# A change to a kernel

A Trainium2 kernel in Tile. Each change is traced through the code before it is run; then its result is given, and at the end why.

## The inputs

From the reference program:

~~~python
D_MODEL = 1024
BATCH = 1
SEQ = 256
DEPTH = 2
MEM_LEN = 256
N_EVEN = (DEPTH + 1) // 2
N_ODD = DEPTH // 2
MIX_WIDTH = D_MODEL
A_WIDTH = MIX_WIDTH // 2
A_CONV = 3
B_WIDTH = MIX_WIDTH - A_WIDTH
POOL_WINDOWS = (2, 4, 8, 16)
B_GROUP = B_WIDTH // len(POOL_WINDOWS)
IN_COLS = 3 * A_WIDTH + B_WIDTH
C_CONV = 31
XATTN_HEADS = 4
XATTN_HEAD_DIM = D_MODEL // XATTN_HEADS
D_FF = ((8 * D_MODEL // 3 + 255) // 256) * 256
N_EXPERTS = 8
TOP_K = 2
D_FF_EXPERT = 7 * D_MODEL // 2
EPS = 1e-6
HEAD_DIM = 64
ROPE_DIM = HEAD_DIM // 4
ROPE_THETA = 500000.0
NORM_EPS = 1e-6
NEG_INF = -1e30
FORCE_SCORE = 1e6
MOBA_HEADS = D_MODEL // (2 * HEAD_DIM)
MOBA_BLOCK = 256
MOBA_TOPK = 3
MOBA_QCHUNK = 32
DIFF_HEADS = D_MODEL // (4 * HEAD_DIM)
DIFF_VDIM = 2 * HEAD_DIM
DIFF_QCHUNK = 128
MOBA_W = MOBA_HEADS * HEAD_DIM
DIFF_QK_W = DIFF_HEADS * 2 * HEAD_DIM
DIFF_V_W = DIFF_HEADS * DIFF_VDIM
EVEN_IN = 3 * MOBA_W + 2 * DIFF_QK_W + DIFF_V_W
EVEN_MIX = MOBA_W + DIFF_V_W
def setup_inputs(seed=0):
    out = dict(first_inputs(seed))
    for name, value in second_inputs(seed + 1).items():
        if name != "x":
            out[name + "_2"] = value
    return out
def setup_inputs(seed=0):
    import zlib
    import numpy as np
    out = dict(_drawn_inputs(seed))
    spreads = {}
    factors = {'ev_pool_scale': 3.487,
     'od_ln_g': 2.895,
     'od_ln_b': 3.144,
     'xa_norm': 8.0,
     'xa_norm_mem': 3.671,
     'norm1_g_2': 8.0,
     'norm2_g_2': 4.464,
     'final_g_2': 8.281,
     'ev_lambda_2': 8.0,
     'ev_subln_g_2': 8.0,
     'od_cmp_pos_2': 5.312,
     'od_cmp_b1_2': 52.304,
     'od_cmp_b2_2': 64.0,
     'moe_bg_2': 8.0,
     'moe_be_2': 8.0}
    for name, (base, spread) in spreads.items():
        noise = np.random.default_rng([zlib.crc32(name.encode()), seed]).standard_normal(out[name].shape)
        drawn = base * np.exp(spread * noise) if base else spread * noise
        out[name] = jnp.asarray(drawn.astype(out[name].dtype))
    for name, factor in factors.items():
        out[name] = (out[name] * factor).astype(out[name].dtype)
    return out
~~~

## The kernel

This version passes the check below. Parts that the changes do not touch are left out, as marked.

~~~python
import math
from collections import deque
from contextlib import ExitStack
import numpy as np
import concourse.bass as bass
import concourse.tile as tile
from concourse import mybir
from concourse.bass import ds
from concourse._compat import with_exitstack
F32 = mybir.dt.float32
F32R = mybir.dt.float32r
I32 = mybir.dt.int32
U32 = mybir.dt.uint32
AF = mybir.ActivationFunctionType
OP = mybir.AluOpType
AX = mybir.AxisListType
D = 1024
S = 256
KC = D // 128
# ... lines 20 to 23 left out
FF1 = 2816
FFE = 3584
NE1 = 8
# ... lines 27 to 32 stand in the diff
C_W = C_MEAN + 128
def shape_constants():
    c = np.zeros((128, C_W), np.float32)
    p = np.arange(128)[:, None]
    f = np.arange(128)[None, :]
    c[:, C_ID:C_ID + 128] = p == f
# ... lines 39 to 41 left out
    c[:, C_MASK:C_MASK + 128] = np.where(f <= p, 0.0, NEG)
    c[:, C_IOTA:C_IOTA + 128] = f
    inv = np.float32(500000.0) ** (-np.arange(0, 16, 2, dtype=np.float32) / np.float32(16))
    for t in range(2):
# ... lines 46 to 48 left out
        end = np.arange(NCMP)[None, :] * 16 + 31
# ... lines 50 to 61 left out
class Stream:
# ... lines 63 to 66 left out
        self.tiles = {}
        self.split = {}
        self.lp = 0
# ... lines 70 to 74 left out
        self.late = deque()
    def add(self, name, ap, shape, kind="split", fn=None):
# ... lines 77 to 83 left out
    def load_to(self, i):
        while self.lp <= min(i, len(self.raws) - 1):
            name, ap, shape, kind, fn = self.raws[self.lp]
# ... lines 87 to 98 left out
    def split_to(self, s):
        k = self.k
        while self.sp <= min(s, len(self.subs) - 1):
            i, j = self.subs[self.sp]
            name, ap, shape, kind, fn = self.raws[i]
# ... lines 104 to 132 left out
    def take(self, name):
        while self.kind(self.cp) == "ada":
            self.split_to(self.cp)
            self.cp += 1
        i, _ = self.subs[self.cp]
        assert self.raws[i][0] == name, (self.raws[i][0], name)
        t, n = self.cp, self.ahead
        while n and t + 1 < len(self.subs):
            t += 1
            n -= self.kind(t) != "ada"
        self.split_to(t)
        self.cp += 1
        if self.k.hook:
            self.k.hook()
        while self.late and self.late[0][0] <= self.cp:
            self.late.popleft()[1]()
        if self.raws[i][3] == "raw":
            return self.tiles.pop(i)
        return self.split.pop(self.cp - 1)
    def defer(self, n, fn):
        self.late.append((self.cp + n, fn))
class Kern:
    NS = 14
# ... lines 156 to 158 left out
    def __init__(self, ctx, tc, A, cst_ap, out, dbg=None, stop=None):
        self.ctx, self.tc, self.A, self.out = ctx, tc, A, out
# ... lines 161 to 163 left out
        self.sb = ctx.enter_context(tc.tile_pool(name="sb", bufs=1))
        self.pp = ctx.enter_context(tc.tile_pool(name="pp", bufs=1, space=bass.MemoryType.PSUM))
        ctx.enter_context(tc.manual_schedule())
        self.W = Stream(self)
        self.cst_ap = cst_ap
        self.flip = 0
    def big(self, name, dt=F32):
        return self.sb.tile([128, 2048], dt, name=name, tag="S8", bufs=self.NS)
    def mid(self, name, shape, dt=F32):
        n = int(np.prod(shape[1:]))
        assert n <= 1152
        t = self.sb.tile([128, 1152], dt, name=name, tag="m4", bufs=self.NM)
        return self.shaped(t, shape)
# ... lines 177 to 186 left out
    def half(self, name, shape, dt=F32):
        return self.shaped(self.sb.tile([128, 512], dt, name=name, tag="m2", bufs=self.N2), shape)
    def small(self, name, shape, dt=F32):
        n = int(np.prod(shape[1:]))
        if n > 32:
            return self.half(name, shape, dt)
        return self.sb.tile(shape, dt, name=name, tag=f"s{n}", bufs=7)
    def ps(self, name="ps"):
        return self.pp.tile([128, 512], F32, name=name, tag="ps", bufs=4)
    def acc(self):
        return self.pp.tile([128, 512], F32, name="acc", tag="acc", bufs=4)
    def mark(self, name):
        if MARKS is not None:
            MARKS.append((name, int(self.nc.get_next_instruction_name().split('-')[-1])))
# ... lines 201 to 203 left out
    def mm(self, out, lhsT, rhs, start, stop, **kw):
        self.nc.tensor.matmul(out, lhsT, rhs, start=start, stop=stop, **kw)
# ... lines 206 to 209 left out
    def tr(self, out, in_, n=128):
        self.nc.tensor.transpose(out, in_, self.cst[:n, C_ID:C_ID + n])
    def evac(self, out, in_):
        self.flip ^= 1
        if self.flip:
            self.nc.scalar.copy(out, in_)
        else:
            self.nc.vector.tensor_copy(out, in_)
    def hilo(self, hi, lo, src):
        self.nc.scalar.copy(hi, src)
        self.nc.vector.tensor_sub(lo, src, hi.bitcast(F32))
    def rsqrt(self, ss, n, w):
        nc = self.nc
        m = self.small("rs_m", [128, w])
        nc.vector.tensor_scalar(m, ss, 1.0 / n, EPS, op0=OP.mult, op1=OP.add)
        y = self.small("rs_y", [128, w])
        u = self.small("rs_u", [128, w])
        nc.vector.tensor_scalar(u.bitcast(I32), m.bitcast(I32), 1, None, op0=OP.logical_shift_right)
        nc.vector.tensor_scalar(y.bitcast(I32), u.bitcast(I32), -1.0, float(0x5F3759DF), op0=OP.mult, op1=OP.add)
        for _ in range(3):
            nc.vector.scalar_tensor_tensor(u, y, -0.5, y, op0=OP.mult, op1=OP.mult)
            nc.vector.tensor_tensor(u, u, m, op=OP.mult)
            nc.vector.scalar_tensor_tensor(y, u, 1.5, y, op0=OP.add, op1=OP.mult)
        return y
# ... lines 234 to 248 left out
        for _ in range(3):
# ... lines 250 to 257 left out
    def chn(self, name, dt=F32):
        return self.big(name, dt).rearrange("p (c s) -> p c s", c=KC)
# ... lines 260 to 284 left out
        for c2 in range(KC // 2):
# ... lines 286 to 294 left out
    def add_in(self, name, ap, off, ld, c0, n=512):
# ... lines 296 to 301 left out
    def add_out(self, name, ap, off, k0, nk):
        for k in range(k0, k0 + nk, 2):
            self.W.add(name, rap(ap, off + k * 128 * D, [[D, 128], [128 * D, 2], [1, D]]), (2, D))
# ... lines 305 to 321 left out
    def proj_tok(self, name, x, nt=2):
        banks = [self.ps("pk") for _ in range(nt)]
        k = 0
        while k < KC:
            w = self.W.take(name)
            for kk in range(w[0].shape[1]):
                for t in range(nt):
                    self.mm3(banks[t], [v[:, k, t * 128:(t + 1) * 128] for v in x],
                             [v[:, kk] for v in w], k == 0, k == KC - 1)
                k += 1
        return banks
    def out_begin(self, nt=2):
        return [[self.acc() for _ in range(2)] for _ in range(nt)]
    def out_chunk(self, name, acc, y, first, last):
        w = self.W.take(name)
        for t in range(len(acc)):
            for h in range(2):
                self.mm3(acc[t][h], [v[:, t * 128:(t + 1) * 128] for v in y],
                         [v[:, 0, h * 512:(h + 1) * 512] for v in w], first, last)
    def add_res(self, h, acc, gate=None):
# ... lines 342 to 351 left out
        nc, A = self.nc, self.A
# ... lines 353 to 363 left out
            self.cst = self.sb.tile([128, C_W], F32, name="cst")
# ... lines 365 to 384 left out
        rt, r, at = self.row_tiles[gi]
        p = self.ps("vc")
# ... lines 387 to 391 left out
    def plan(self):
        A, W = self.A, self.W
        add_in, add_out = self.add_in, self.add_out
# ... lines 395 to 411 left out
        for i in range(7):
# ... lines 413 to 418 left out
            if i > 0:
                add_out("ffn_d", A["ev_ffn_down"], 0, 4 * (i - 1), 4 if i < 6 else 2)
# ... lines 421 to 425 left out
        add_out("pw2", A["od_pw2_w"], 0, 0, 8)
# ... lines 427 to 431 left out
        for n in range(len(units) + 1):
            if n < len(units):
                e, i = units[n]
                add_in("m1_g", gu, e * D * 2 * FFE, 2 * FFE, 512 * i)
                add_in("m1_u", gu, e * D * 2 * FFE, 2 * FFE, FFE + 512 * i)
# ... lines 437 to 447 stand in the diff
            for q in range(2):
                W.add("cmp_w1", rap(A["od_cmp_w1_2"], kv * 2048 * 256 + q * 1024 * 256,
                                    [[256, 128], [128 * 256, 8], [1, 256]]), (8, 256), "raw")
        add_out("o2_out", A["od_w_out_2"], 0, 0, 8)
        self.plan_moe2(1)
    def plan_kv(self, l, cols):
        for c in cols:
            self.add_in("kv", self.A["xa_wkv"], l * D * 2048, 2048, 512 * c)
    def plan_cross(self, l, some_ada):
# ... lines 457 to 459 left out
        self.add_out("xo", self.A["xa_wo"], l * D * D, 0, 8)
        some_ada(4)
    def plan_moe2(self, l):
        A = self.A
# ... lines 464 to 486 left out
    def ada_end(self, a, l, which):
        nc = self.nc
        v = a.rearrange("q (k p) -> q k p", k=KC) if which < 3 or which == 5 else a.rearrange("q (p k) -> q k p", k=KC)
        sm = self.small("adas", [128, KC])
# ... lines 491 to 501 left out
    def gate_rows(self, l, which):
        g = self.mid("grow", [128, D])
        for q in range(2):
            dg = self.half("dg", [128, 4, 128])
            for c in range(4):
                self.nc.vector.tensor_scalar(dg[:, c], self.cst[:, C_ID:C_ID + 128],
                                             self.modc[:, l, which, 4 * q + c:4 * q + c + 1], None, op0=OP.mult)
            p = self.ps("gr")
            self.mm(p, self.ones, dg.rearrange("p a b -> p (a b)"), True, True)
            self.nc.scalar.copy(g[:, q * 512:(q + 1) * 512], p)
        return g
    def even_mixer(self, x, fill0, fill):
# ... lines 514 to 553 left out
        yh, yl = self.chn("yh", F32R), self.chn("yl", F32R)
        b = self.proj_T("ev_in", x)
        for j in range(2):
            v = gc[:, 2 * j:2 * j + 2]
            nc.vector.tensor_tensor(v, b[j], v, op=OP.mult)
            self.hilo(yh[:, 2 * j:2 * j + 2], yl[:, 2 * j:2 * j + 2], v)
        fill()
        for j in range(2):
            p = self.ps("pl").rearrange("p (j s) -> p j s", j=2)
            for g in (2 * j, 2 * j + 1):
                self.mm(p[:, g % 2], self.poolw[:, g], u[:, g, 8:264], True, True)
# ... lines 565 to 574 stand in the diff
        self.nc.sync.dma_start(mem, self.A["mem"].rearrange("o (t p) d -> p (o t) d", p=128))
        x, _ = self.norm_T(mem, lambda c: self.col("xa_norm_mem", 8 * l + c))
        return {"x": x}
    def mem_kv(self, m, cols):
        for c in cols:
            if c == 0:
                m["kT"] = self.chn("kT")
            if c == 2:
                m["v"] = self.tok("vm")
            if c < 2:
                b = self.proj_T("kv", m["x"])
                for j in range(2):
                    self.evac(m["kT"][:, 4 * c + 2 * j:4 * c + 2 * j + 2], b[j])
            else:
                b = self.proj_tok("kv", m["x"])
                for t in range(2):
                    self.evac(m["v"][:, t, (c - 2) * 512:(c - 1) * 512], b[t])
    def cross(self, l, h, m, fill=None):
# ... lines 593 to 598 left out
        qT = self.chn("qT")
# ... lines 600 to 603 left out
        P = self.big("P").rearrange("p (t h m) -> p t h m", t=2, h=4)
        mx = self.small("xmx", [128, 8])
        sm = self.small("xsm", [128, 8])
        rs = self.small("xrs", [128, 8])
        banks = {}
        for hp in range(2):
            for t in range(2):
                p = banks[hp, t] = self.ps("sc").rearrange("p (j m) -> p j m", j=2)
                for j in range(2):
                    hd = 2 * hp + j
# ... lines 614 to 618 left out
        for hp in range(2):
            for t in range(2):
                i = 4 * t + 2 * hp
                for j in range(2):
                    nc.scalar.activation(P[:, t, 2 * hp + j], banks[hp, t][:, j], AF.Exp, bias=mx[:, i + j:i + j + 1],
                                         scale=1.0 / 16, accum_out=sm[:, i + j:i + j + 1])
# ... lines 625 to 629 left out
        yh, yl = self.chn("yh", F32R), self.chn("yl", F32R)
        def turn(hd):
            p = self.acc().rearrange("p (m s) -> p m s", m=2)
            for m in range(2):
                for t in range(2):
                    self.tr(p[:, m, t * 128:(t + 1) * 128], P[:, t, hd, m * 128:(m + 1) * 128])
            self.evac(PT[:, hd], p)
# ... lines 637 to 644 left out
        for hd in range(4):
# ... lines 646 to 651 left out
        x, _ = self.norm_T(h, lambda c: self.col("ev_norm_ffn", c))
        acc = self.out_begin()
# ... lines 654 to 680 left out
        x, _ = self.norm_T(h, lambda c: self.col("od_norm_mix", c))
# ... lines 682 to 709 left out
        dg = {}
# ... lines 711 to 725 left out
        self.W.lo = nc.gpsimd
# ... lines 727 to 763 left out
        self.W.lo = nc.vector
# ... lines 765 to 767 left out
        for c2 in range(4):
# ... lines 769 to 775 left out
        pv = self.ps("var")
        for c2 in range(4):
# ... lines 778 to 785 left out
        yh, yl = self.chn("yh", F32R), self.chn("yl", F32R)
        for c2 in range(4):
# ... lines 788 to 805 left out
        w1 = self.small("w1", [128, 2, 1])
# ... lines 807 to 809 left out
        nc.vector.tensor_scalar(w1, d, 1.0, None, op0=OP.add)
        nc.vector.reciprocal(w1, w1)
        nc.vector.tensor_tensor(w2, w1, d, op=OP.mult)
# ... lines 813 to 834 left out
        P = self.half(name, [128, 2, 128])
# ... lines 836 to 839 left out
    def gather(self, xs, P, g, b=None):
# ... lines 841 to 857 left out
        late = deque()
# ... lines 859 to 907 left out
        pv = p.rearrange("p (c s) -> p c s", c=4)
# ... lines 909 to 920 left out
                p = self.ps("sa")
# ... lines 922 to 930 left out
        pg, pu = self.ps("fg"), self.ps("fu")
# ... lines 932 to 949 left out
    def moe1(self, h):
        nc, A = self.nc, self.A
# ... lines 952 to 965 left out
        m8, fx, w1, w2 = self.top2(lg, 8, None)
# ... lines 967 to 984 left out
        cm = self.small("cm", [128, 2, 8])
        mk = self.small("mk", [128, 2, 8])
        nc.vector.tensor_scalar(cm, comb, fit, None, op0=OP.mult)
        nc.vector.tensor_scalar(mk, mask, fit, None, op0=OP.mult)
        CT = {}
        def prep(e):
            P = self.one_hot("Pe", rk, mk, e)
# ... lines 992 to 998 left out
    def rope(self, v, t, lead):
# ... lines 1000 to 1003 left out
        for base in (C_COS, C_SIN):
            c = self.cst[:, base + 8 * t:base + 8 * t + 8]
            for _ in range(len(shape) - 2):
                c = c[:, None]
            cs.append(c.to_broadcast(shape))
        n = int(np.prod(shape[1:]))
        tm = []
        for i in range(4):
# ... lines 1012 to 1016 left out
            tm.append(x)
        nc.vector.tensor_tensor(tm[0], a, cs[0], op=OP.mult)
        nc.vector.tensor_tensor(tm[1], b, cs[1], op=OP.mult)
        nc.vector.tensor_tensor(tm[2], b, cs[0], op=OP.mult)
# ... lines 1021 to 1038 stand in the diff
                dst = qk[t][:, o:o + 512] if kind == "q" else v[:, t, o:o + 512]
# ... lines 1040 to 1150 stand in the diff
        w2 = self.half("cw2", [128, 2, 2, 128])
        for kv in range(2):
            for d in range(2):
                nc.gpsimd.dma_start(w2[:, kv, :, d * 64:(d + 1) * 64],
                                    rap(A["od_cmp_w2_2"], kv * 256 * 64, [[64, 128], [128 * 64, 2], [1, 64]]))
        b2k = sb.tile([128, 1], F32, name="b2k")
        for d in range(2):
# ... lines 1158 to 1225 stand in the diff
            pos = self.cols[:, p0:p0 + 16]
            base = cT[:, kv]
            pst = base.ap[0]
            for g in range(4):
                b0 = base[:, g, 0:1]
# ... lines 1231 to 1244 stand in the diff
                    self.mm(p[:, :60], w2[:, 0, f], hid[:, f], f == 0, f == 1)
                nc.scalar.activation(kc, p[:, :60], AF.Identity, bias=b2k)
            else:
                for g in range(4):
                    for f in range(2):
                        self.mm(p[:NCMP, g * 64:(g + 1) * 64], hid[:, f, g * NCMP:(g + 1) * NCMP], w2[:, 1, f, 0:64],
                                f == 0, f == 1)
# ... lines 1252 to 1335 stand in the diff
        rt = sb.tile([128, KC, 20], F32, name="rt", tag="rt", bufs=2)
        nc.gpsimd.dma_start(rt[:, :, 0:4], rap(A["moe_wg_2"], l * D * 4, [[32, 128], [4, 8], [1, 4]]))
        nc.gpsimd.dma_start(rt[:, :, 4:20], rap(A["moe_we_2"], l * D * 16, [[128, 128], [16, 8], [1, 16]]))
        br = sb.tile([128, 20], F32, name="br", tag="br", bufs=2)
# ... lines 1340 to 1344 left out
        xT = self.chn("xT2")
        for c2 in range(KC // 2):
            p = self.ps("xt").rearrange("p (j s) -> p j s", j=2)
            for j in range(2):
                c = 2 * c2 + j
                for t in range(2):
                    self.tr(p[:, j, t * 128:(t + 1) * 128], xs[:, t, c * 128:(c + 1) * 128])
# ... lines 1352 to 1390 left out
        _, fe, w1, w2 = self.top2(e8, 8, None)
# ... lines 1392 to 1409 left out
        self.W.depth = 7
# ... lines 1411 to 1426 left out
        gate = self.gate_rows(l, 5)
# ... lines 1428 to 1433 left out
        nc, A = self.nc, self.A
# ... lines 1435 to 1481 left out
        self.W.depth = 10
# ... lines 1483 to 1516 left out
def tile_kernel(ctx, tc, A, cst_ap, out, dbg=None, stop=None):
# ... lines 1518 to 1536 left out
    cst = shape_constants()
# ... lines 1538 to 1544 left out
~~~

## The check

Each version is built for the chip and then run in the instruction-level simulator with its race detector on. The run must end, and the outputs must be finite and agree with the reference within bounds. A version can fail by a data race, a semaphore race, a deadlock, NaN or inf, wrong values, a read of memory that it has not written, or a refusal by the build. The simulator fills memory that was never written with NaN and refuses most reads of bytes that still belong to an earlier tile. Tile gives a tile its slot at its first write; tiles of one tag take their slots in the order in which the code first writes them, while other ready work may be reordered; a deadlock over slots is found when the kernel is built. The race detector takes semaphore waits and drains, with what follows from them, as order. Queue order serves between TensorE's matmuls and transposes, except in the row-tile case below; on another engine it does not order a compute instruction's write after an earlier compute instruction's read, whatever the distance. It also counts as data races, when nothing orders them, two engines on one PSUM bank and 32-partition quadrant, reads included; two matmuls from different row tiles of one tiling mode into one bank and quadrant; and two Pool instructions in which different Q7 cores both read or both write the same 16 partitions, the cores being counted from each operand's start partition. A wait on an engine's compute instruction covers its earlier compute instructions. Most reads of SBUF or PSUM bytes last written under another tensor's name are refused, padding included.

## Change 1, to the kernel above

~~~diff
--- before.py
+++ after.py
@@ -27,6 +27,8 @@
 NG2 = 4
 FF2 = 256
 NCMP = 15
+E2_ORDER = (3, 4, 5, 0, 1, 2)
+E2_OUT = (4, 5, 0, 1, 6, 7, 2, 3)
 C_ID, C_TRI, C_ONE, C_MASK, C_IOTA = 0, 128, 256, 384, 512
 C_COS, C_SIN, C_CMP, C_VAL, C_POOL = 640, 656, 672, 702, 704
 C_MEAN = C_POOL + 64
@@ -437,11 +439,12 @@
             if n > 0:
                 e, i = units[n - 1]
                 add_out("m1_d", dn, e * FFE * D, 4 * i, 4)
-        for c in range(6):
+        for c in E2_ORDER:
             add_in("e2_in", A["ev_w_in_2"], 0, 3072, 512 * c)
-        add_out("e2_out", A["ev_w_out_2"], 0, 0, 8)
+        for k in E2_OUT[::2]:
+            add_out("e2_out", A["ev_w_out_2"], 0, k, 2)
         self.plan_moe2(0)
-        for c in range(5):
+        for c in (2, 3, 4, 0, 1):
             add_in("o2_in", A["od_w_in_2"], 0, 2608, 512 * c)
         W.add("o2_gate", rap(A["od_w_in_2"], 2560, [[2608, 128], [128 * 2608, 8], [1, 48]]), (8, 48), "raw")
         for kv in range(2):
@@ -565,10 +568,10 @@
             for g in (2 * j, 2 * j + 1):
                 self.scaled_hilo(yh[:, 4 + g], yl[:, 4 + g], p[:, g % 2], self.col("ev_pool_scale", g), None)
         return yh, yl
-    def out_proj(self, name, y, h, gate=None):
+    def out_proj(self, name, y, h, gate=None, order=tuple(range(KC))):
         acc = self.out_begin()
-        for k in range(KC):
-            self.out_chunk(name, acc, [v[:, k] for v in y], k == 0, k == KC - 1)
+        for k in order:
+            self.out_chunk(name, acc, [v[:, k] for v in y], k == order[0], k == order[-1])
         self.add_res(h, acc, gate and gate())
     def mem_norm(self, l):
         mem = self.tok("mem")
@@ -1021,18 +1024,38 @@
         nc.vector.tensor_tensor(tm[3], a, cs[1], op=OP.mult)
         nc.vector.tensor_sub(a, tm[0], tm[1])
         nc.vector.tensor_tensor(b, tm[2], tm[3], op=OP.add)
-    def cmask(self, n):
-        return self.cst[:, None, C_MASK:C_MASK + 128].to_broadcast([128, n, 128])
+    def mask_parts(self):
+        m = self.half("mkr", [128, 256 + 2 * NCMP], F32R)
+        self.nc.scalar.copy(m[:, 0:128], self.cst[:, C_ID:C_ID + 128])
+        self.nc.scalar.copy(m[:, 128:256], self.cst[:, C_MASK:C_MASK + 128])
+        self.nc.scalar.copy(m[:, 256:], self.cst[:, C_CMP:C_CMP + 2 * NCMP])
+        return m[:, 0:128], m[:, None, 128:256].to_broadcast([128, 2, 128]), m[:, 256:]
+    def turn_pair(self, dst, src, c):
+        p = self.acc().rearrange("p (j s) -> p j s", j=2)
+        for j in range(2):
+            for t in range(2):
+                self.tr(p[:, j, t * 128:(t + 1) * 128], src[t][:, (c + j) * 128:(c + j + 1) * 128])
+        self.evac(dst, p)
+    def out_pair(self, y, o, c2):
+        p = self.acc().rearrange("p (j s) -> p j s", j=2)
+        for j in range(2):
+            for t in range(2):
+                c = 2 * c2 + j
+                self.tr(p[:, j, t * 128:(t + 1) * 128], o[:, t, c * 128:(c + 1) * 128])
+        self.hilo(y[0][:, 2 * c2:2 * c2 + 2], y[1][:, 2 * c2:2 * c2 + 2], p)
     def even2(self, x, h):
         nc, A = self.nc, self.A
         lamt = self.half("lamt", [128, 4, 64])
         nc.gpsimd.dma_start(lamt, rap(A["ev_lambda_2"], 0, [[0, 128], [64, 4], [1, 64]]))
         sub = self.half("sub", [128, 128])
         nc.gpsimd.dma_start(sub, rap(A["ev_subln_g_2"], 0, [[0, 128], [1, 128]]))
+        idr, mkr, _ = self.mask_parts()
         qk = [self.big(f"qk{t}") for t in range(2)]
         v = self.tok("v2")
+        qkT = [self.chn(f"qkT{i}") for i in range(2)]
         place = {0: ("q", 0), 1: ("q", 512), 2: ("v", 0), 3: ("q", 1024), 4: ("q", 1536), 5: ("v", 512)}
-        for c in range(6):
+        late = []
+        for c in E2_ORDER:
             b = self.proj_tok("e2_in", x)
             kind, o = place[c]
             for t in range(2):
@@ -1040,111 +1063,115 @@
                 self.evac(dst, b[t])
                 if kind == "q":
                     self.rope(qk[t][:, o:o + 512].rearrange("p (a d) -> p a d", d=64), t, 1)
+            for c2 in late:
+                self.turn_pair(qkT[c2 // 4][:, (2 * c2) % 8:(2 * c2) % 8 + 2], qk, 2 * c2)
+            late = [o // 256, o // 256 + 1] if kind == "q" else []
+            if c == 5:
+                lam = self.sb.tile([128, 2], F32, name="lam")
+                jk = self.half("lamj", [128, 64])
+                for i in range(2):
+                    nc.vector.scalar_tensor_tensor(jk, lamt[:, 2 * i], 1.0, lamt[:, 2 * i + 1], op0=OP.mult,
+                                                   op1=OP.mult, accum_out=lam[:, i:i + 1])
+                nc.scalar.activation(lam, lam, AF.Exp)
+                nlam = self.sb.tile([128, 1], F32, name="nlam")
+                nc.vector.tensor_sub(nlam, lam[:, 1:2], lam[:, 0:1])
+                nc.vector.tensor_scalar(nlam, nlam, -0.2, None, op0=OP.add)
+                nc.vector.tensor_scalar(sub, sub, 0.8, None, op0=OP.mult)
         self.mark('e2_att')
-        lam = self.sb.tile([128, 2], F32, name="lam")
-        jk = self.half("lamj", [128, 64])
-        for i in range(2):
-            nc.vector.scalar_tensor_tensor(jk, lamt[:, 2 * i], 1.0, lamt[:, 2 * i + 1], op0=OP.mult, op1=OP.mult,
-                                           accum_out=lam[:, i:i + 1])
-        nc.scalar.activation(lam, lam, AF.Exp)
-        nlam = self.sb.tile([128, 1], F32, name="nlam")
-        nc.vector.tensor_sub(nlam, lam[:, 1:2], lam[:, 0:1])
-        nc.vector.tensor_scalar(nlam, nlam, -0.2, None, op0=OP.add)
-        qkT = [self.chn(f"qkT{i}") for i in range(2)]
-        for c2 in range(8):
-            p = self.ps("qt").rearrange("p (j s) -> p j s", j=2)
-            for j in range(2):
-                for t in range(2):
-                    c = 2 * c2 + j
-                    self.tr(p[:, j, t * 128:(t + 1) * 128], qk[t][:, c * 128:(c + 1) * 128])
-            self.evac(qkT[c2 // 4][:, (2 * c2) % 8:(2 * c2) % 8 + 2], p)
         o = self.tok("o2")
-        sub8 = sub
-        nc.vector.tensor_scalar(sub8, sub, 0.8, None, op0=OP.mult)
-        def soft(i):
-            src = qkT[i // 8]
-            j = i % 8
-            pb = 64 * (j % 2)
-            q, k = src[pb:pb + 64, j // 2], src[pb:pb + 64, 4 + j // 2]
-            p = self.ps("s2")
-            self.mm(p[:, 0:128], q[:, 0:128], k[:, 0:128], True, True)
-            self.mm(p[:, 128:384], q[:, 128:256], k, True, True)
-            dg = p[:, 0:512].rearrange("p (a b) -> p a b", b=256)[:, :, 0:128]
-            nc.vector.tensor_tensor(dg, dg, self.cmask(2), op=OP.add)
-            mx = self.small("mx2", [128, 2])
-            sm = self.small("sm2", [128, 2])
-            rs = self.small("rs2", [128, 2])
-            nc.vector.reduce_max(mx[:, 0:1], p[:, 0:128], axis=AX.X)
-            nc.vector.reduce_max(mx[:, 1:2], p[:, 128:384], axis=AX.X)
+        y = self.chn("yh", F32R), self.chn("yl", F32R)
+        ss = self.small("ss8", [128, 2, 4])
+        st = {}
+        def score(u):
+            src, c = (qkT[1], u) if u < 4 else (qkT[0], u - 4)
+            pa = self.ps("sa")[:, :256].rearrange("p (m s) -> p m s", m=2)
+            pb = self.ps("sb").rearrange("p (m s) -> p m s", m=2)
+            for m in range(2):
+                q, k = src[64 * m:64 * m + 64, c], src[64 * m:64 * m + 64, 4 + c]
+                self.mm(pa[:, m], q[:, 0:128], k[:, 0:128], m == 0, False, skip_group_check=True)
+                self.mm(pb[:, m], q[:, 128:256], k, m == 0, False, skip_group_check=True)
+            self.mm(pa, idr, mkr, False, True, skip_group_check=True)
+            self.mm(pb[:, :, 128:256], idr, mkr, False, True, skip_group_check=True)
+            mx = self.small("mx4", [128, 4])
+            nc.vector.reduce_max(mx[:, 0:4:2], pa, axis=AX.X)
+            nc.vector.reduce_max(mx[:, 1:4:2], pb, axis=AX.X)
             nc.vector.tensor_scalar(mx, mx, -0.125, None, op0=OP.mult)
-            P = self.half("P2", [128, 384])
-            nc.scalar.activation(P[:, 0:128], p[:, 0:128], AF.Exp, bias=mx[:, 0:1], scale=0.125, accum_out=sm[:, 0:1])
-            nc.scalar.activation(P[:, 128:384], p[:, 128:384], AF.Exp, bias=mx[:, 1:2], scale=0.125,
-                                 accum_out=sm[:, 1:2])
+            st[u] = [pa, pb, mx]
+        def exps(u):
+            pa, pb, mx = st[u]
+            sm = self.small("sm4", [128, 4])
+            P = self.mid("P2", [128, 768])
+            for m in range(2):
+                nc.scalar.activation(P[:, m * 128:(m + 1) * 128], pa[:, m], AF.Exp, bias=mx[:, 2 * m:2 * m + 1],
+                                     scale=0.125, accum_out=sm[:, 2 * m:2 * m + 1])
+                nc.scalar.activation(P[:, 256 + m * 256:512 + m * 256], pb[:, m], AF.Exp,
+                                     bias=mx[:, 2 * m + 1:2 * m + 2], scale=0.125,
+                                     accum_out=sm[:, 2 * m + 1:2 * m + 2])
+            st[u] = [P, sm]
+        def turn(u):
+            P, sm = st[u]
+            T = self.mid("T2", [128, 768])
+            ta, tb = self.acc(), self.acc()
+            for a in range(4):
+                self.tr(ta[:, a * 128:(a + 1) * 128], P[:, a * 128:(a + 1) * 128])
+            for a in range(2):
+                self.tr(tb[:, a * 128:(a + 1) * 128], P[:, 512 + a * 128:640 + a * 128])
+            nc.scalar.copy(T[:, 0:512], ta)
+            nc.vector.tensor_copy(T[:, 512:768], tb[:, :256])
+            st[u] = [T, sm]
+        def value(u):
+            T, sm = st.pop(u)
+            rs = self.small("rs4", [128, 4])
             nc.vector.reciprocal(rs, sm)
-            return P, rs
-        def av(P, vh, w):
-            pt = self.ps("pt2")
-            for a in range(3):
-                self.tr(pt[:, a * 128:(a + 1) * 128], P[:, a * 128:(a + 1) * 128])
-            T = self.half("T2", [128, 384])
-            self.evac(T, pt[:, :384])
+            w = 128 if u < 4 else 64
             po = self.acc()
-            self.mm(po[:, 0:w], T[:, 0:128], vh(0), True, True)
-            self.mm(po[:, w:2 * w], T[:, 128:256], vh(0), True, False)
-            self.mm(po[:, w:2 * w], T[:, 256:384], vh(1), False, True)
-            return po
-        maps = list(range(16))
-        ready = {}
-        pend = {}
-        def finish(i):
-            P, rs = ready.pop(i)
-            if i < 8:
-                po = av(P, lambda t: v[:, t, i * 64:(i + 1) * 64], 64)
-                for t in range(2):
-                    nc.vector.tensor_scalar(o[:, t, i * 64:(i + 1) * 64], po[:, t * 64:(t + 1) * 64], rs[:, t:t + 1],
-                                            None, op0=OP.mult)
+            for m in range(2):
+                c0 = 512 + u * 128 if u < 4 else (2 * (u - 4) + m) * 64
+                vh = [v[:, t, c0:c0 + w] for t in range(2)]
+                d = po[:, 2 * m * w:2 * m * w + w]
+                self.mm(d, T[:, m * 128:(m + 1) * 128], vh[0], True, True)
+                d = po[:, 2 * m * w + w:2 * m * w + 2 * w]
+                self.mm(d, T[:, 256 + m * 256:384 + m * 256], vh[0], True, False)
+                self.mm(d, T[:, 384 + m * 256:512 + m * 256], vh[1], False, True)
+            pv = po[:, :4 * w].rearrange("p (m t d) -> p m t d", m=2, t=2)
+            rv = rs.rearrange("p (m t) -> p m t", m=2)
+            if u >= 4:
+                dst = o[:, :, (u - 4) * 128:(u - 3) * 128].rearrange("p t (m d) -> p m t d", m=2)
+                nc.vector.tensor_tensor(dst, pv, rv[:, :, :, None].to_broadcast([128, 2, 2, w]), op=OP.mult)
                 return
-            hd, m = divmod(i - 8, 2)
-            po = av(P, lambda t: v[:, t, 512 + hd * 128:512 + (hd + 1) * 128], 128)
-            if m == 1:
-                nc.vector.tensor_scalar(rs, rs, nlam, None, op0=OP.mult)
+            nc.vector.tensor_scalar(rs[:, 2:4], rs[:, 2:4], nlam, None, op0=OP.mult)
+            tm = self.half("tm2", [128, 2, 2, 128])
+            nc.vector.tensor_tensor(tm, pv, rv[:, :, :, None].to_broadcast([128, 2, 2, w]), op=OP.mult)
+            d = o[:, :, 512 + u * 128:640 + u * 128]
+            nc.gpsimd.tensor_tensor(d, tm[:, 0], tm[:, 1], op=OP.add)
             for t in range(2):
-                d = o[:, t, 512 + hd * 128:512 + (hd + 1) * 128]
-                s = po[:, t * 128:(t + 1) * 128]
-                if m == 0:
-                    nc.vector.tensor_scalar(d, s, rs[:, t:t + 1], None, op0=OP.mult)
-                else:
-                    nc.vector.scalar_tensor_tensor(d, s, rs[:, t:t + 1], d, op0=OP.mult, op1=OP.add)
-        LAG = 2
-        for i in range(16 + LAG):
-            if i < 16:
-                ready[i] = soft(i)
-            if i >= LAG:
-                finish(i - LAG)
+                jk2 = self.small("jk2", [128, 128])
+                nc.scalar.activation(jk2, d[:, t], AF.Square, accum_out=ss[:, t, u:u + 1])
+        def subnorm():
+            r = self.rsqrt(ss.rearrange("p a b -> p (a b)"), 128, 8)
+            for t in range(2):
+                for hd in range(4):
+                    d = o[:, t, 512 + hd * 128:512 + (hd + 1) * 128]
+                    nc.vector.scalar_tensor_tensor(d, d, r[:, 4 * t + hd:4 * t + hd + 1], sub, op0=OP.mult, op1=OP.mult)
+        for j in range(8 + 4):
+            if j < 8:
+                score(j)
+            if 0 <= j - 2 < 8:
+                turn(j - 2)
+            if j < 8:
+                exps(j)
+            if 0 <= j - 3 < 8:
+                value(j - 3)
+            if j == 8:
+                subnorm()
+            if j == 9:
+                self.out_pair(y, o, 2)
+                self.out_pair(y, o, 0)
+            if j == 10:
+                self.out_pair(y, o, 3)
+        self.out_pair(y, o, 1)
         self.mark('e2_norm')
-        ss = self.small("ss8", [128, 2, 4])
-        for t in range(2):
-            for hd in range(4):
-                d = o[:, t, 512 + hd * 128:512 + (hd + 1) * 128]
-                jk2 = self.small("jk2", [128, 128])
-                nc.vector.scalar_tensor_tensor(jk2, d, 1.0, d, op0=OP.mult, op1=OP.mult, accum_out=ss[:, t, hd:hd + 1])
-        r = self.rsqrt(ss.rearrange("p a b -> p (a b)"), 128, 8)
-        for t in range(2):
-            for hd in range(4):
-                d = o[:, t, 512 + hd * 128:512 + (hd + 1) * 128]
-                nc.vector.scalar_tensor_tensor(d, d, r[:, 4 * t + hd:4 * t + hd + 1], sub8, op0=OP.mult, op1=OP.mult)
-        self.out_proj("e2_out", self.to_chn(o), h, lambda: self.gate_rows(0, 2))
-    def to_chn(self, o):
-        yh, yl = self.chn("yh", F32R), self.chn("yl", F32R)
-        for c2 in range(4):
-            p = self.ps("oT").rearrange("p (j s) -> p j s", j=2)
-            for j in range(2):
-                for t in range(2):
-                    c = 2 * c2 + j
-                    self.tr(p[:, j, t * 128:(t + 1) * 128], o[:, t, c * 128:(c + 1) * 128])
-            self.hilo(yh[:, 2 * c2:2 * c2 + 2], yl[:, 2 * c2:2 * c2 + 2], p)
-        return yh, yl
+        self.out_proj("e2_out", y, h, lambda: self.gate_rows(0, 2), E2_OUT)
     def odd2(self, x, h):
         nc, A = self.nc, self.A
         sb = self.sb
@@ -1158,68 +1185,50 @@
             nc.gpsimd.dma_start(b2k[d * 64:(d + 1) * 64], rap(A["od_cmp_b2_2"], 0, [[1, 64], [1, 1]]))
         b2v = self.half("b2v", [128, 64])[:16]
         nc.gpsimd.dma_start(b2v, rap(A["od_cmp_b2_2"], 64, [[0, 16], [1, 64]]))
+        idr, mkr, cmr = self.mask_parts()
+        dup = self.big("dup").rearrange("p (t i g r d) -> p t i g r d", t=2, i=2, g=4, r=2)
+        kv4 = self.big("nkv").rearrange("p (t i g d) -> p t i g d", t=2, i=4, g=4)
+        for i in range(3):
+            b = self.proj_tok("o2_in", x)
+            for t in range(2):
+                if i == 0:
+                    src = b[t].rearrange("p (i d) -> p i d", i=8)[:, :, None].to_broadcast([128, 8, 2, 64])
+                    self.evac(dup[:, t].rearrange("p i g r d -> p (i g) r d"), src)
+                    self.rope(dup[:, t, 0].rearrange("p g r d -> p (g r) d"), t, 1)
+                else:
+                    d = kv4[:, t, 2 * i - 2:2 * i]
+                    self.evac(d.rearrange("p i g d -> p (i g d)"), b[t])
+                    self.rope(d[:, 0], t, 1)
         qq = self.tok("nq")
         q = [qq[:, t] for t in range(2)]
-        kv6 = [self.big(f"nkv{t}") for t in range(2)]
-        for c in range(5):
+        def query(c):
             b = self.proj_tok("o2_in", x)
             for t in range(2):
-                dst = q[t][:, c * 512:(c + 1) * 512] if c < 2 else kv6[t][:, (c - 2) * 512:(c - 1) * 512]
-                self.evac(dst, b[t])
-            if c == 1:
+                d = q[t][:, c * 512:(c + 1) * 512]
+                self.evac(d.rearrange("p (r g d) -> p g r d", r=4, g=2),
+                          b[t].rearrange("p (g r d) -> p g r d", g=2, r=4))
+                self.rope(d.rearrange("p (a d) -> p a d", d=64), t, 1)
+        query(0)
+        self.mark('o2_mid')
+        cT = self.chn("cT").rearrange("p (v g) s -> p v g s", v=2)
+        kT2 = self.chn("kT2")[:, :4].rearrange("p (g b) s -> p g b s", b=2)
+        for b in range(2):
+            p = self.acc().rearrange("p (j s) -> p j s", j=2)
+            for g in range(2):
                 for t in range(2):
-                    self.rope(q[t].rearrange("p (a d) -> p a d", d=64), t, 1)
-        self.mark('o2_mid')
-        wgt = self.W.take("o2_gate")
-        gt = sb.tile([128, 2, 48], F32, name="gt")
-        pg = self.ps("gt")
-        for t in range(2):
-            for part in range(2):
-                for c in range(KC):
-                    self.mm(pg[:, t * 48:(t + 1) * 48], x[part].bitcast(F32)[:, c, t * 128:(t + 1) * 128], wgt[:, c],
-                            part == 0 and c == 0, part == 1 and c == KC - 1)
-        gf = gt.rearrange("p t g -> p (t g)")
-        nc.scalar.activation(gf, pg[:, :96], AF.Tanh, scale=0.5)
-        nc.vector.tensor_scalar(gf, gf, 0.5, 0.5, op0=OP.mult, op1=OP.add)
-        for t in range(2):
-            gv = gt[:, t].rearrange("p (h b) -> p h b", b=3)[:, :, 0:1]
-            nc.vector.tensor_scalar(gv, gv, self.cst[:, C_VAL + t:C_VAL + t + 1], None, op0=OP.mult)
-        dup = [self.big(f"dup{t}") for t in range(2)]
-        vva = self.mid("vv", [128, 4, 4, 64])
-        vv = [vva[:, 2 * t:2 * t + 2] for t in range(2)]
-        for t in range(2):
-            s6 = kv6[t][:, :1536].rearrange("p (i g d) -> p i g d", i=6, g=4)
-            self.rope(s6[:, 0:6:2], t, 2)
-            for i, src in enumerate((0, 1, 2, 4)):
-                dv = dup[t][:, i * 512:(i + 1) * 512].rearrange("p (g r d) -> p g r d", g=4, r=2)
-                for r in range(2):
-                    (nc.vector.tensor_copy if r else nc.scalar.copy)(dv[:, :, r], s6[:, src])
-            for i, src in enumerate((3, 5)):
-                nc.scalar.copy(vv[t][:, i], s6[:, src])
-        qT = self.chn("nqT")
-        for c2 in range(4):
-            p = self.ps("qt").rearrange("p (j s) -> p j s", j=2)
-            for j in range(2):
-                for t in range(2):
-                    c = 2 * c2 + j
-                    self.tr(p[:, j, t * 128:(t + 1) * 128], q[t][:, c * 128:(c + 1) * 128])
-            self.evac(qT[:, 2 * c2:2 * c2 + 2], p)
-        kT2 = self.chn("kT2").rearrange("p (g b) s -> p g b s", b=2)
-        cT = self.chn("cT").rearrange("p (v g) s -> p v g s", v=2)
-        for i in range(4):
+                    self.tr(p[:, g, t * 128:(t + 1) * 128],
+                            kv4[:, t, 2 * b, 2 * g:2 * g + 2].rearrange("p g d -> p (g d)"))
+            self.evac(kT2[:, :, b], p)
+        for i in range(2):
             for g2 in range(2):
-                p = self.ps("kt").rearrange("p (j s) -> p j s", j=2)
+                p = self.acc().rearrange("p (j s) -> p j s", j=2)
                 for j in range(2):
-                    g = 2 * g2 + j
                     for t in range(2):
-                        self.tr(p[:, j, t * 128:(t + 1) * 128], dup[t][:, i * 512 + g * 128:i * 512 + (g + 1) * 128])
-                if i >= 2:
-                    self.evac(kT2[:, 2 * g2:2 * g2 + 2, i - 2], p)
-                else:
-                    self.evac(cT[0:64, i, 2 * g2:2 * g2 + 2], p[0:64])
-                    self.evac(cT[64:128, i, 2 * g2:2 * g2 + 2, 0:255], p[64:128, :, 1:256])
-        kc = self.half("kcmp", [128, 60])
-        vc = self.half("vcmp", [128, 4, 64])
+                        self.tr(p[:, j, t * 128:(t + 1) * 128],
+                                dup[:, t, i, 2 * g2 + j].rearrange("p r d -> p (r d)"))
+                self.evac(cT[0:64, i, 2 * g2:2 * g2 + 2], p[0:64])
+                self.evac(cT[64:128, i, 2 * g2:2 * g2 + 2, 0:255], p[64:128, :, 1:256])
+        blks = []
         for kv in range(2):
             blk = self.mid("blk", [128, 16, 60])
             p0 = self.col0["od_cmp_pos_2"] + 16 * kv
@@ -1231,14 +1240,37 @@
                 src = bass.AP(tensor=b0.tensor, offset=b0.offset, ap=[list(pst), [2, 16], [16, NCMP]])
                 nc.vector.tensor_tensor(blk[:, :, g * NCMP:(g + 1) * NCMP], src,
                                         pos[:, :, None].to_broadcast([128, 16, NCMP]), op=OP.add)
+            blks.append(blk)
+        query(1)
+        wgt = self.W.take("o2_gate")
+        gt = sb.tile([128, 2, 48], F32, name="gt")
+        pg = self.ps("gt")
+        for t in range(2):
+            for part in range(2):
+                for c in range(KC):
+                    self.mm(pg[:, t * 48:(t + 1) * 48], x[part].bitcast(F32)[:, c, t * 128:(t + 1) * 128], wgt[:, c],
+                            part == 0 and c == 0, part == 1 and c == KC - 1)
+        gf = gt.rearrange("p t g -> p (t g)")
+        nc.scalar.activation(gf, pg[:, :96], AF.Tanh, scale=0.5)
+        nc.vector.tensor_scalar(gf, gf, 0.5, 0.5, op0=OP.mult, op1=OP.add)
+        for t in range(2):
+            gv = gt[:, t].rearrange("p (h b) -> p h b", b=3)[:, :, 0:1]
+            nc.vector.tensor_scalar(gv, gv, self.cst[:, C_VAL + t:C_VAL + t + 1], None, op0=OP.mult)
+        qT = self.chn("nqT")
+        kc = self.half("kcmp", [128, 60])
+        vc = self.half("vcmp", [128, 4, 64])
+        for kv in range(2):
             hid = self.small("hid", [128, 2, 60])
             ph = self.ps("hd").rearrange("p (f n) -> p f n", f=2)
             w1 = [self.W.take("cmp_w1") for _ in range(2)]
             for f in range(2):
                 for lp in range(16):
-                    self.mm(ph[:, f, :60], w1[lp // 8][:, lp % 8, f * 128:(f + 1) * 128], blk[:, lp], lp == 0, lp == 15)
+                    self.mm(ph[:, f, :60], w1[lp // 8][:, lp % 8, f * 128:(f + 1) * 128], blks[kv][:, lp],
+                            lp == 0, lp == 15)
                 nc.scalar.activation(hid[:, f], ph[:, f, :60], AF.Gelu_apprx_tanh,
                                      bias=self.col("od_cmp_b1_2", 2 * kv + f))
+            for c2 in (2 * kv, 2 * kv + 1):
+                self.turn_pair(qT[:, 2 * c2:2 * c2 + 2], q, 2 * c2)
             p = self.ps("kc")
             if kv == 0:
                 for f in range(2):
@@ -1252,84 +1284,91 @@
                 nc.vector.tensor_tensor(vc[:NCMP], p[:NCMP, :256].rearrange("p (g e) -> p g e", g=4),
                                         b2v[:NCMP, None].to_broadcast([NCMP, 4, 64]), op=OP.add)
         self.mark('o2_att')
-        cm = self.cst[:, C_CMP:C_CMP + 2 * NCMP].rearrange("p (t n) -> p t n", t=2)
         o = self.tok("on")
-        def soft(i):
+        y = self.chn("yh", F32R), self.chn("yl", F32R)
+        gh = gt.rearrange("p t (h b) -> p t h b", b=3)
+        st = {}
+        def score(i):
             g = i // 4
-            pb = 64 * (i % 2)
-            qh = qT[pb:pb + 64, i // 2]
-            k2 = kT2[pb:pb + 64, g]
-            p1 = self.ps("n1")
+            pb = 64 * (g % 2)
+            qh = qT[pb:pb + 64, 4 * (g // 2) + i % 4]
+            k2 = kT2[pb:pb + 64, g // 2]
             p0 = self.ps("n0")
             v0 = p0[:, 0:256].rearrange("p (b s) -> p b s", b=2)
             vcm = p0[:, 256:256 + 2 * NCMP].rearrange("p (t n) -> p t n", t=2)
-            v1 = p1.rearrange("p (b s) -> p b s", b=2)
-            self.mm(v0, qh[:, 0:128], k2[:, :, 0:128], True, True)
+            v1 = self.ps("n1").rearrange("p (b s) -> p b s", b=2)
+            self.mm(v0, qh[:, 0:128], k2[:, :, 0:128], True, False, skip_group_check=True)
             for t in range(2):
-                self.mm(vcm[:, t], qh[:, t * 128:(t + 1) * 128], kc[pb:pb + 64, g * NCMP:(g + 1) * NCMP], True, True)
-            self.mm(p1, qh[:, 128:256], k2, True, True)
-            nc.vector.tensor_tensor(v0, v0, self.cmask(2), op=OP.add)
-            nc.vector.tensor_tensor(vcm, vcm, cm, op=OP.add)
-            nc.vector.tensor_tensor(v1[:, :, 128:256], v1[:, :, 128:256], self.cmask(2), op=OP.add)
+                self.mm(vcm[:, t], qh[:, t * 128:(t + 1) * 128], kc[pb:pb + 64, g * NCMP:(g + 1) * NCMP], False, False,
+                        skip_group_check=True)
+            self.mm(v0, idr, mkr, False, False, skip_group_check=True)
+            self.mm(p0[:, 256:256 + 2 * NCMP], idr, cmr, False, True, skip_group_check=True)
+            self.mm(v1, qh[:, 128:256], k2, True, False, skip_group_check=True)
+            self.mm(v1[:, :, 128:256], idr, mkr, False, True, skip_group_check=True)
             mx = self.small("mx6", [128, 6])
+            nc.vector.reduce_max(mx[:, 2:6:2], v0, axis=AX.X)
+            nc.vector.reduce_max(mx[:, 0:2], vcm, axis=AX.X)
+            nc.vector.reduce_max(mx[:, 3:6:2], v1, axis=AX.X)
+            nc.vector.tensor_scalar(mx, mx, -0.125, None, op0=OP.mult)
+            st[i] = [v0, v1, vcm, mx]
+        def exps(i):
+            v0, v1, vcm, mx = st[i]
             sm = self.small("sm6", [128, 6])
-            rs = self.small("rs6", [128, 6])
-            nc.vector.reduce_max(mx[:, 0:2], vcm, axis=AX.X)
-            nc.vector.reduce_max(mx[:, 2:4], v0, axis=AX.X)
-            nc.vector.reduce_max(mx[:, 4:6], v1, axis=AX.X)
-            nc.vector.tensor_scalar(mx, mx, -0.125, None, op0=OP.mult)
             P = self.mid("Pn", [128, 800])
             for b in range(2):
-                nc.scalar.activation(P[:, 768 + 16 * b:768 + 16 * b + NCMP], vcm[:, b], AF.Exp, bias=mx[:, b:b + 1],
-                                     scale=0.125, accum_out=sm[:, b:b + 1])
-                nc.scalar.activation(P[:, b * 128:(b + 1) * 128], v0[:, b], AF.Exp, bias=mx[:, 2 + b:3 + b],
-                                     scale=0.125, accum_out=sm[:, 2 + b:3 + b])
-                nc.scalar.activation(P[:, 256 + b * 256:512 + b * 256], v1[:, b], AF.Exp, bias=mx[:, 4 + b:5 + b],
-                                     scale=0.125, accum_out=sm[:, 4 + b:5 + b])
+                for src, d, n, c in ((v0, b * 128, 128, 2 + 2 * b), (vcm, 768 + 16 * b, NCMP, b),
+                                     (v1, 256 + b * 256, 256, 3 + 2 * b)):
+                    nc.scalar.activation(P[:, d:d + n], src[:, b], AF.Exp, bias=mx[:, c:c + 1], scale=0.125,
+                                         accum_out=sm[:, c:c + 1])
+            st[i] = [P, sm]
+        def turn(i):
+            P, sm = st[i]
+            T = self.mid("Tn", [128, 1024])
+            ta, tb = self.acc(), self.acc()
+            for a in range(4):
+                self.tr(ta[:, a * 128:(a + 1) * 128], P[:, a * 128:(a + 1) * 128])
+            for a in range(2):
+                self.tr(tb[:, a * 128:(a + 1) * 128], P[:, 512 + a * 128:512 + (a + 1) * 128])
+                self.tr(tb[:NCMP, 256 + a * 128:256 + (a + 1) * 128], P[:, 768 + 16 * a:768 + 16 * a + NCMP])
+            nc.scalar.copy(T[:, :512], ta)
+            nc.vector.tensor_copy(T[:, 512:768], tb[:, :256])
+            nc.scalar.copy(T[:NCMP, 768:1024], tb[:NCMP, 256:512])
+            st[i] = [T, sm]
+        def value(i):
+            T, sm = st.pop(i)
+            g = i // 4
+            rs = self.small("rs6", [128, 6])
+            rv = rs.rearrange("p (b t) -> p b t", b=3)
             nc.vector.reciprocal(rs, sm)
-            gh = gt.rearrange("p t (h b) -> p t h b", b=3)
-            nc.vector.tensor_tensor(rs[:, 0:2], rs[:, 0:2], gh[:, :, i, 0], op=OP.mult)
-            nc.vector.tensor_tensor(rs[:, 2:6].rearrange("p (t b) -> p t b", t=2),
-                                    rs[:, 2:6].rearrange("p (t b) -> p t b", t=2), gh[:, :, i, 1:3], op=OP.mult)
-            return P, rs
-        def finish(i, P, rs):
-            g = i // 4
-            pa, pb2 = self.ps("na"), self.ps("nb")
-            T = self.mid("Tn", [128, 1024])
-            for a in range(4):
-                self.tr(pa[:, a * 128:(a + 1) * 128], P[:, a * 128:(a + 1) * 128])
-            for a in range(2):
-                self.tr(pb2[:, a * 128:(a + 1) * 128], P[:, 512 + a * 128:512 + (a + 1) * 128])
-                self.tr(pb2[:NCMP, 256 + a * 128:256 + (a + 1) * 128], P[:, 768 + 16 * a:768 + 16 * a + NCMP])
-            self.evac(T[:, :512], pa)
-            self.evac(T[:, 512:768], pb2[:, :256])
-            self.evac(T[:NCMP, 768:1024], pb2[:NCMP, 256:512])
+            nc.vector.tensor_tensor(rv, rv, gh[:, :, i].rearrange("p t b -> p b t"), op=OP.mult)
             po = self.acc()
-            vs = lambda b, t: vv[t][:, b, g]
+            pv = po[:, :384].rearrange("p (b t d) -> p b t d", b=3, t=2)
             for t in range(2):
-                self.mm(po[:, t * 64:(t + 1) * 64], T[:NCMP, 768 + t * 128:768 + (t + 1) * 128], vc[:NCMP, g], True, True)
+                self.mm(pv[:, 0, t], T[:NCMP, 768 + t * 128:768 + (t + 1) * 128], vc[:NCMP, g], True, True)
             for b in range(2):
-                self.mm(po[:, 128 + b * 64:192 + b * 64], T[:, b * 128:(b + 1) * 128], vs(b, 0), True, True)
-            for b in range(2):
+                vs = [kv4[:, t, 1 + 2 * b, g] for t in range(2)]
                 c = 256 + b * 256
-                self.mm(po[:, 256 + b * 64:320 + b * 64], T[:, c:c + 128], vs(b, 0), True, False)
-                self.mm(po[:, 256 + b * 64:320 + b * 64], T[:, c + 128:c + 256], vs(b, 1), False, True)
-            for t in range(2):
-                d = o[:, t, i * 64:(i + 1) * 64]
-                nc.vector.tensor_scalar(d, po[:, t * 64:(t + 1) * 64], rs[:, t:t + 1], None, op0=OP.mult)
-                for b in range(2):
-                    c = 128 + t * 128 + b * 64
-                    nc.vector.scalar_tensor_tensor(d, po[:, c:c + 64], rs[:, 2 + 2 * t + b:3 + 2 * t + b], d,
-                                                   op0=OP.mult, op1=OP.add)
-        LAG = 1
-        ready = {}
-        for i in range(16 + LAG):
-            if i < 16:
-                ready[i] = soft(i)
-            if i >= LAG:
-                finish(i - LAG, *ready.pop(i - LAG))
+                self.mm(pv[:, 1 + b, 0], T[:, b * 128:(b + 1) * 128], vs[0], True, True)
+                self.mm(pv[:, 1 + b, 1], T[:, c:c + 128], vs[0], True, False)
+                self.mm(pv[:, 1 + b, 1], T[:, c + 128:c + 256], vs[1], False, True)
+            tm = self.half("tmn", [128, 3, 2, 64])
+            nc.vector.tensor_tensor(tm, pv, rv[:, :, :, None].to_broadcast([128, 3, 2, 64]), op=OP.mult)
+            nc.gpsimd.tensor_tensor(tm[:, 0], tm[:, 0], tm[:, 1], op=OP.add)
+            nc.gpsimd.tensor_tensor(o[:, :, i * 64:(i + 1) * 64], tm[:, 0], tm[:, 2], op=OP.add)
+        for j in range(16 + 3):
+            if j < 16:
+                score(j)
+            if 0 <= j - 2 < 16:
+                turn(j - 2)
+            if j < 16:
+                exps(j)
+            if 0 <= j - 3 < 16:
+                value(j - 3)
+            if j - 4 in (3, 7, 11):
+                self.out_pair(y, o, (j - 4) // 4)
+        self.out_pair(y, o, 3)
         self.mark('o2_out')
-        self.out_proj("o2_out", self.to_chn(o), h, lambda: self.gate_rows(1, 2))
+        self.out_proj("o2_out", y, h, lambda: self.gate_rows(1, 2))
     def moe2(self, l, h):
         nc, A = self.nc, self.A
         sb = self.sb
~~~

### Trace

1. Hunks in order.
- `E2_ORDER`, `E2_OUT`: new order constants.
- `plan`: `e2_in` in order 3,4,5,0,1,2; `e2_out` pairs from k=4,0,6,2; `o2_in` in order 2,3,4,0,1.
- `out_proj`: `order` argument; start and stop flags from `order[0]`, `order[-1]`.
- `cmask` replaced by `mask_parts` (tag `m2`, F32R), plus `turn_pair` and `out_pair` (tag `acc`).
- `even2` projection: `qkT` transposes run one trip late; `lam` moves under `c == 5`.
- `even2` attention: `score`/`exps`/`turn`/`value`, two maps per unit in banks `pa`, `pb` (tag `ps`); masks added by matmul; GpSimd adds on SBUF.
- `odd2` projection: `dup`, `kv4`, permuted `q`, packed `kT2`, `blks` held over `query(1)`, gate moved later.
- `odd2` attention: same four stages, banks `p0`, `v1`, `kv4` as values.

2. Do plan and takes agree? `E2_OUT[::2]` is (4,0,6,2). Each `add_out(...,k,2)` supplies rows k and k+1, giving 4,5,0,1,6,7,2,3, the same as `E2_OUT`. `start` falls on k=4 and `stop` on k=3. In `odd2` the takes are three `o2_in` (columns 1024–2559), `query(0)`, `query(1)`, `o2_gate`, then four `cmp_w1`, as planned.

3. Are the `qkT` chunks written before they are read?
- c=3: o=1024, `late=[4,5]`, run during c=4.
- c=4: o=1536, `late=[6,7]`, run during c=5, which resets `late` to empty.
- c=0: `[0,1]`, run at c=1. c=1: `[2,3]`, run at c=2, the last trip.
- For c2=7, `turn_pair` reads columns 14·128 to 2048 and writes `qkT[1][:, 6:8]`.

All eight pairs are written before `score(0)`. `nlam` and the scaled `sub` come from trip c=5, before their use.

4. `mask_parts`: width 256+30=286 fits the 512 of `half`. ScalarE writes all three parts before any read. `idr` is [128,128], and `mkr` broadcasts to [128,2,128], 256 moving columns. An F32R operand written by `scalar.copy` matches `hilo`. Whether the builder takes a zero-step moving pattern, or an F32R matmul into a group opened in F32, the Trainium skill does not say. The tile `mkr` stays live through the attention, and `N2` is in lines left out.

5. Accumulation bits in `even2.score`. The matmul `self.mm(pa[:, m], ..., m == 0, False)` starts the bank at m=0. The Trainium skill, "PSUM — Partial Sum Buffer", states that a first matmul clears the bits of the whole bank on the written quadrants, and a later one overwrites where the bit is clear. So m=1 overwrites columns 128–255, and `self.mm(pa, idr, mkr, False, True)` adds onto 0–255. For `pb` the mask goes to columns 128–255 and 384–511, both already written. The sums come out right in issue order.

6. Do the writes into one bank come from different row tiles? The operands are `q, k = src[64 * m:64 * m + 64, c], src[64 * m:64 * m + 64, 4 + c]`. For u=0 the four matmuls are:
- `pa[:,0]`, operands at partitions 0–63, K=64, M=128
- `pb[:,0]`, partitions 0–63
- `pa[:,1]`, partitions 64–127
- `pb[:,1]`, partitions 64–127

The Trainium skill, "TensorE: Matmul & The Clock Gate", states that the row position follows the start partition of the operands. So m=0 is row tile 0 and m=1 is row tile 64, both of one 64×128 mode. `pa` is a single `ps` tile, one 2 KiB bank, with m=0 at bytes 0–511 and m=1 at bytes 512–1023, across all four quadrants. `pb` is shared the same way. Only TensorE instructions stand between the two writes. The m=1 operands come from the same evacuations as the m=0 ones (`qkT[1][:,0]`, `qkT[1][:,4]`), so no data wait on them lies between the writes. Tile gives two TensorE instructions queue order only, and the check does not accept queue order across row tiles. The removed `soft(i)` took a fresh `self.ps("s2")` per map, with one `pb` per bank, and that separation is now lost. This is a PSUM bank race, present in every unit u=0..7, first at u=0.

7. `ps` slots in `even2`, 4 buffers, two per unit. `score(0)` and `score(1)` fill all four. `score(2)` needs the banks of unit 0, released by `exps(0)` from trip j=0. `turn(0)` follows `score(2)` on TensorE and needs only `exps(0)`. No cycle forms here. For `acc`, trip j=3 has `turn(1)` taking two and `value(0)` taking one, and each is released by copies issued directly after it.

8. Two engines on one bank in `even2`? `ta` is read by ScalarE and `tb` by VectorE, in separate banks. On `pa`, the Exp waits on `mx`, written by VectorE after both `reduce_max`, and that wait covers the earlier reads. In `out_pair`, `hilo`'s VectorE read waits for ScalarE's `hi`.

9. Indices in `value`. `mx` and `sm` are laid out as (m,t), with `0:4:2` for t=0, which matches `rv`. `rs[:, 2:4]` is map 1, scaled by `nlam`. For u=3, c0=896 and w=128, ending at 1024. For u=7, m=1, c0=448. The GpSimd add reads and writes SBUF from partition 0 only. `value(3)` runs at j=6, before `subnorm` at j=8.
- `out_pair` 2 and 0 at j=9 need u=0,1 and u=4,5, done by j=8.
- Pair 3 at j=10 needs `subnorm`.
- Pair 1 needs u=7, done at j=10.

The small tag `s4` (7 buffers) holds `mx4`, `sm4`, `rs4`: at j=3 the live ones are sm0, sm1, sm2, mx3, sm3, rs0, six at most. Tag `s8` holds `ss` plus three from `rsqrt`.

10. `odd2` layout. `q` is stored per half as (r,g,d), so chunk 4·(g//2)+r holds g%2 at partition 64·(g%2), matching `qh`. `kT2[:, :, b]` takes `kv4[:, t, 2*b]`, the old kinds 2 and 4, which are roped through `d[:, 0]`. The values at indices 1 and 3 are the old kinds 3 and 5. `dup[:, t, 0]` is roped, as kind 0 was.

11. `odd2.score`. All K=64 matmuls into `p0` use one `pb`, and the mask matmuls are K=128, a different tiling mode, so the pairing of step 6 does not recur. In `turn`, `tb` is read by VectorE and then ScalarE, and Tile serializes two engines on one bank within a tensor. The `m4` load of `blks`, `Pn`, `Tn` depends on `NM`, which is left out.

12. Weighing. The build could still stop on the unseen `NM`, `N2` or the new mask operand forms, but no printed line shows that. The fault of step 6 follows from printed lines and holds on every schedule. It is met in `even2.score(0)`, before anything in `odd2`. The forecast is a data race between the m=0 and m=1 matmuls into `pa` and `pb`.

Verdict before the run: it fails with a data race (chance of passing: 7 in 100).

### Result

The version failed with a data race.

~~~text
PsumBankConflict: PSUM bank conflict (core 0): PE WRITE(sa_16239) and the earlier PE WRITE(sa_16239) both use PSUM bank 3, partitions 0-31, and nothing orders them: the earlier instruction is PE instruction #8769 and engine PE is only synchronized with PE instructions through #8712. PSUM collision: two Tensor Engine matmuls from different row tiles (stationary operands at SBUF partitions 0 and 64, tiling mode 64x128) write the same PSUM bank quadrant (partitions 0-127 and 0-127) without ordering. The PE array runs different row tiles of one tiling mode concurrently; on trn2 this is NRT error 1004 (PSUM_COLLISION) at 4 or more fp32 columns per matmul and silently wrong sums at 1-2 columns.
Prior Instruction I-16241 :  PE Matmult out=[dt.float32@sa_16239_set:[[512, 128], [1, 128]]] in=[dt.float32@qkT1_15665_set+1024:[[2048, 64], [1, 128]], dt.float32@qkT1_15665_set:[[2048, 64], [1, 128]]] start_tensor_calc=True stop_tensor_calc=False tile_size=(64, 128) tile_position=(0, 0) 
Current Instruction I-16243 :  PE Matmult out=[dt.float32@sa_16239_set+128:[[512, 128], [1, 128]]] in=[dt.float32@qkT1_15665_set+132096:[[2048, 64], [1, 128]], dt.float32@qkT1_15665_set+131072:[[2048, 64], [1, 128]]] start_tensor_calc=False stop_tensor_calc=False tile_size=(64, 128) tile_position=(64, 0) 
~~~

## Trying a fix

Step 6 of the trace found this fault: `sa_16239` is `pa` of `score(0)`. I-16241, at tile_position (0, 0), is the m=0 write, and I-16243, at (64, 0) and column 128, is the m=1 write. Each map needs its own bank, which also cures `pb`.

~~~diff
--- before.py
+++ after.py
@@ -1085,15 +1085,15 @@
         def score(u):
             src, c = (qkT[1], u) if u < 4 else (qkT[0], u - 4)
-            pa = self.ps("sa")[:, :256].rearrange("p (m s) -> p m s", m=2)
-            pb = self.ps("sb").rearrange("p (m s) -> p m s", m=2)
-            for m in range(2):
+            pa, pb = self.ps("sa"), self.ps("sb")
+            for m, p in enumerate((pa, pb)):
                 q, k = src[64 * m:64 * m + 64, c], src[64 * m:64 * m + 64, 4 + c]
-                self.mm(pa[:, m], q[:, 0:128], k[:, 0:128], m == 0, False, skip_group_check=True)
-                self.mm(pb[:, m], q[:, 128:256], k, m == 0, False, skip_group_check=True)
-            self.mm(pa, idr, mkr, False, True, skip_group_check=True)
-            self.mm(pb[:, :, 128:256], idr, mkr, False, True, skip_group_check=True)
+                self.mm(p[:, 0:128], q[:, 0:128], k[:, 0:128], True, False, skip_group_check=True)
+                self.mm(p[:, 128:384], q[:, 128:256], k, False, False, skip_group_check=True)
+                dg = p[:, 0:512].rearrange("p (a b) -> p a b", b=256)[:, :, 0:128]
+                self.mm(dg, idr, mkr, False, True, skip_group_check=True)
             mx = self.small("mx4", [128, 4])
-            nc.vector.reduce_max(mx[:, 0:4:2], pa, axis=AX.X)
-            nc.vector.reduce_max(mx[:, 1:4:2], pb, axis=AX.X)
+            for m, p in enumerate((pa, pb)):
+                nc.vector.reduce_max(mx[:, 2 * m:2 * m + 1], p[:, 0:128], axis=AX.X)
+                nc.vector.reduce_max(mx[:, 2 * m + 1:2 * m + 2], p[:, 128:384], axis=AX.X)
             nc.vector.tensor_scalar(mx, mx, -0.125, None, op0=OP.mult)
             st[u] = [pa, pb, mx]
@@ -1103,7 +1103,7 @@
             P = self.mid("P2", [128, 768])
             for m in range(2):
-                nc.scalar.activation(P[:, m * 128:(m + 1) * 128], pa[:, m], AF.Exp, bias=mx[:, 2 * m:2 * m + 1],
+                nc.scalar.activation(P[:, m * 128:(m + 1) * 128], st[u][m][:, 0:128], AF.Exp, bias=mx[:, 2 * m:2 * m + 1],
                                      scale=0.125, accum_out=sm[:, 2 * m:2 * m + 1])
-                nc.scalar.activation(P[:, 256 + m * 256:512 + m * 256], pb[:, m], AF.Exp,
+                nc.scalar.activation(P[:, 256 + m * 256:512 + m * 256], st[u][m][:, 128:384], AF.Exp,
                                      bias=mx[:, 2 * m + 1:2 * m + 2], scale=0.125,
                                      accum_out=sm[:, 2 * m + 1:2 * m + 2])
~~~

Each bank now takes K=64 matmuls from one row tile only, then a K=128 mask matmul of another mode. The mask lands on columns 0-127 and 256-383, all written before, and columns 384-511 are never read. A unit still holds two `ps` tiles, so the slot count stands. The remaining risk is a second fault in `even2` or `odd2` that this stop hid, such as wrong values from the F32R masks; it weighs moderately. Chance of passing: 80 in 100.

The patched version passed the check.

The pass confirms that one bank per map cures the fault in the simulator, for `pa` and `pb` alike; the patched version was not run on a chip. No order was added by hand. Given up are the paired reductions, now four `reduce_max` per unit instead of two, and the direct succession of the two row tiles: a K=128 mask matmul now stands between the K=64 matmuls of m=0 and m=1. The number of mask matmuls stays two.

## Why change 1 failed

The rule stands in the message and in the Trainium skill, "PSUM — Partial Sum Buffer": different row tiles may not access one bank at once, and software must keep them apart. The removed `soft(i)` was protected by one `self.ps("s2")` per map. A chip could fail too (not run): for such writes that meet in time the page reports error 1004 from 4 fp32 columns per matmul, and these write 128.

The trace in hindsight. The forecast before the run was right, and step 6 decided it. One detail of step 7 is wrong without effect on the verdict: `value(0)`'s `acc` bank is read out by VectorE's multiply `nc.vector.tensor_tensor(tm, pv, ...)`, not by a copy. Steps 4 and 11 left `N2` and `NM` open as left-out lines; the build accepted this version, so no slot deadlock arose. It also accepted the broadcast `mkr` operand and the F32R mask matmul doubted in step 4. The `pb` conflict named in step 6 is not shown by the failing run, which stopped at `pa`; the patched version no longer has two row tiles in `pb`. Its pass, with `odd2` unchanged, supports steps 10 and 11 in the simulator only.

To carry over. When a change packs several matmuls with K of 64 or less into one PSUM bank, compare the start partitions of their operands. Different row tiles of one tiling mode, such as partitions 0 and 64 at K=64, need separate banks or quadrants, or an order between their writes other than queue order. Disjoint columns of one bank do not keep the writes apart.
